# A change to a kernel

A Trainium2 kernel in raw Bass. Each change is traced through the code before it is run; then its result is given, and at the end why.

## The inputs

From the reference program:

~~~python
D_MODEL = 1024
BATCH = 1
SEQ = 128
DEPTH = 2
DEC_BATCH = 1
DEC_SEQ = 512
PAST_LEN = 128
GRID_W = 64
HEAD_DIM = 64
N_BRANCH = 4
BRANCH_DIM = D_MODEL // N_BRANCH
NA_HEADS = BRANCH_DIM // HEAD_DIM
NA_WIN_H = 8
NA_WIN_W = 16
NA_QCOLS = 16
NA_KCOLS = 32
SWA_Q_HEADS = BRANCH_DIM // HEAD_DIM
SWA_KV_HEADS = 2
SWA_WINDOW = 128
SWA_BLOCK = 128
FNET_GROUPS = 4
FNET_GROUP_DIM = BRANCH_DIM // FNET_GROUPS
DIFF_HEADS = 4
DIFF_V_DIM = BRANCH_DIM // DIFF_HEADS
DIFF_QK_DIM = DIFF_V_DIM // 2
D_FF = ((-(-8 * D_MODEL // 3)) + 255) // 256 * 256
Q_BLOCK = 128
ROPE_BASE = 10000.0
NORM_EPS = 1e-6
NEG_INF = -1e30
NA_W = NA_HEADS * HEAD_DIM
SWA_QW = SWA_Q_HEADS * HEAD_DIM
SWA_KW = SWA_KV_HEADS * HEAD_DIM
FNET_W = FNET_GROUPS * FNET_GROUP_DIM
DIFF_QKW = DIFF_HEADS * 2 * DIFF_QK_DIM
DIFF_VW = DIFF_HEADS * DIFF_V_DIM
SPLIT_SIZES = (NA_W, NA_W, NA_W, SWA_QW, SWA_KW, SWA_KW, FNET_W, DIFF_QKW, DIFF_QKW, DIFF_VW)
kernel_name = "hybrid_flow_prefix_step"
~~~

The reference program's inputs, by name, type and shape:

~~~text
x_prompt: float32 [1, 128, 1024]
x_sample: float32 [1, 512, 1024]
cache_na_kv: float32 [1, 2, 2, 128, 4, 64]
cache_swa_kv: float32 [1, 2, 2, 128, 2, 64]
cache_diff_kv: float32 [1, 2, 2, 128, 4, 64]
c: float32 [1, 1024]
c_ctx: float32 [1024]
norm1_g: float32 [2, 1024]
norm2_g: float32 [2, 1024]
ada_w: float32 [2, 1024, 6144]
ada_b: float32 [2, 6144]
w_in: float32 [2, 1024, 2304]
na_rpb: float32 [2, 4, 15, 31]
swa_sink: float32 [2, 4]
diff_lambda: float32 [2, 4, 32]
diff_subln_g: float32 [2, 64]
w_branch: float32 [2, 4, 256, 1024]
w_gate: float32 [2, 1024, 4096]
b_gate: float32 [2, 4096]
w_o: float32 [2, 1024, 1024]
w_ffn_in: float32 [2, 1024, 5632]
w_ffn_out: float32 [2, 2816, 1024]
final_norm_g: float32 [1024]
~~~

## The kernel

This version passes the check below. Parts that the changes do not touch are left out, as marked.

~~~python
from contextlib import ExitStack
import math
import numpy as np
import concourse.bass as bass
from concourse import mybir
F32 = mybir.dt.float32
F32R = mybir.dt.float32r
ALU = mybir.AluOpType
ACT = mybir.ActivationFunctionType
AX = mybir.AxisListType
P = 128
DM = 1024
KD = DM // P
NCTX, NLAT = 128, 512
T = NCTX + NLAT
TH = T // 2
TILES = T // P
L = 2
DFF = 2816
HD = 64
GRID_W = 64
PAST = 128
KEYS = NLAT + PAST
EPS = 1e-6
SC_HEAD = HD ** -0.5
LOWEST = -3.0e38
SC_DIFF = 32 ** -0.5
NA_Q, SWA_Q, DIFF_Q, NA_K, DIFF_K, SWA_K = 0, 2, 4, 6, 8, 10
IN_A, IN_B = 10, 8
QK = IN_A + 1
V_NA, V_SWA, V_DIFF = 0, 256, 384
NBR = 4
FA, FB = 12, 10
N_GATE = KD * NBR
SLOTS = (IN_A + IN_B, N_GATE, KD, 2 * FA, KD, 2 * FB, KD)
SLOT0 = [sum(SLOTS[:i]) for i in range(8)]
CHUNKS = (IN_A + IN_B, 2 * N_GATE, KD, 2 * FA, KD, 2 * FB, KD)
D0 = [sum(CHUNKS[:i]) // 2 for i in range(8)]
UNITS = (KD, KD + 2, KD, KD, FA, KD, FB)
PER_SLOT = SLOT0[7] // 2
PER_DR = D0[7]
W_IN, GATE, W_O, FF_A, OUT_A, FF_B, OUT_B = range(7)
ADA_A, ADA_B = 0, 48
AG_E, AG_L = 2, 4
ROUNDS = 2 * (AG_E + AG_L)
MODS_LATE, MODS_EARLY = 768, 832
def groups_in(l):
    return (0, 1, 2) if l == 0 else (1, 2)
NV_TM = IN_B - 1
NS = NLAT // 2 + 1
PAIRS = [("na", t, c) for t in (None, 0, 1, 2, 3) for c in range(2)] + \
        [("swa", t, c) for t in (None, 0, 1, 2, 3) for c in range(2)] + \
        [("df", t, h) for t in (None, 0, 1, 2, 3) for h in range(4)]
NP = len(PAIRS)
F_OF = [sum(1 if k == "df" else 2 for k, _, _ in PAIRS[:p]) for p in range(NP + 1)]
NF = F_OF[NP]
BRANCH_ORDER = (2, 0, 1, 3)
STEPS = KD + 2
TURN_NA, TURN_SWA, TURN_DF = 11, 21, NP
def step_order():
    first = NBR * KD - KD
    jobs = [[(n, k) for k in range(STEPS)] for n in range(N_GATE)]
    order = [step for n in range(first) for step in jobs[n]]
    order += jobs[first][:KD] + jobs[first + 1][:KD] + jobs[first][KD:] + jobs[first + 1][KD:]
    return order + [step for n in range(first + 2, N_GATE) for step in jobs[n]]
def fill_plan():
    order, at, fill = step_order(), 0, {}
    def take(p, place, n):
        nonlocal at
        fill[p, place] = order[at:at + n]
        at += n
# ... lines 72 to 87 left out
FILL = fill_plan()
def gates_in(p, place):
    return [n for n, k in FILL.get((p, place), ()) if k == KD - 1]
def ups_in(p, place):
    return [n for n, k in FILL.get((p, place), ()) if k == STEPS - 1]
def ups_of(p):
    return [n for place in "axbz" for n in ups_in(p, place)]
def starts_in(p):
    return [n for place in "faxbz" for n, k in FILL.get((p, place), ()) if k == 0]
def job(n):
    b, kd = BRANCH_ORDER[n // KD], n % KD
    return b, kd, NBR * kd + b
def span_of(kind, t):
    if t is None:
        return 0, 0
    if kind != "swa":
        return 0, 4
    lo, hi = max(0, t - 1), min(3, t + 1)
    return lo, hi - lo + 1
V_N1, V_N2, V_ADAB, V_BG, V_SINK, V_SUBG, V_LAM, V_LI, NV = 0, 8, 16, 64, 96, 100, 101, 229, 231
C_ID, C_ONE, C_RS, C_RD, C_CB, C_SB, C_C1, C_S1, NCC = [i * P for i in range(9)]
def build(nc, xT, ada, adb, win, wgu, wo, wff, wfa, wfb, vec, cond, fgv, cst, rope, dft, bias, ckT, cvt,
          yT, okT, ovt):
    with ExitStack() as ctx:
        def sem(name):
            return ctx.enter_context(nc.semaphore(name))
        def at(off, name, shape, dt=F32):
            return nc.alloc_sbuf_tensor_at(name, shape, dt, offset=off)
        where = 16512
        def room(size):
            nonlocal where
            where += -(-size // 32) * 32
            return where - -(-size // 32) * 32
        TB = 4 * T
# ... lines 122 to 127 left out
        H = at(b_, "H", [P, 2, KD, T], F32R)
        adae = at(b_, "adae", [P, 2 * AG_E, 4, KD * P])
        V = at(c_, "V", [P, TILES, 640])
        G = at(c_, "G", [P, 2, FA, T], F32R)
        BR = at(e_, "BR", [P, 2, 4, T], F32R)
# ... lines 133 to 139 left out
        prob, sp = at(prob_, "prob", [P, 2, KEYS + 1]), at(sp_, "sp", [P, 2, KEYS + 1])
        cv, bt = at(cv_, "cv", [P, 640]), at(bt_, "bt", [P, 2, KEYS])
        sm = at(prob_, "sm", [P, 4, KD * P])
        smc, smc3, smh = at(c_, "smc", [P, 3, KD * P]), at(pts_, "smc3", [P, 1, KD * P]), at(b_, "smh", [P, 4, KD * P])
        o_ = room(TILES * 256 * 4)
        otm, FU = at(o_, "otm", [P, TILES, 256]), at(o_, "FU", [P, TILES, 256])
        grow = at(room(KD * P * 4), "grow", [P, KD * P])
        tmp = at(room(4 * TB), "tmp", [P, 4, T])
        wst = at(room(2 * FA * P * 4), "wst", [P, 2, FA * P])
        wr = at(room(4 * FA * P * 4), "wr", [P, 2, 2, FA * P], F32R)
        con = at(room(NCC * 4), "con", [P, NCC])
        cds = at(room(KD * 32 * 4), "cds", [P, KD, 32])
        vc = at(room(NV * 4), "vc", [P, NV])
        cd = at(room(KD * 2 * 4), "cd", [P, KD, 2])
        fg = at(room(KD * 4), "fg", [P, KD])
        mod = at(room(48 * 2 * 4), "mod", [P, 48, 2])
        am = at(room(2 * KD * 2 * 4), "am", [P, 2, KD, 2])
        st = at(room(96 * 4), "st", [P, 96])
        assert where <= 229344, where
        nm, rs, rv = st[:, 0:4], st[:, 4:8], st[:, 64:72]
        lam2, neglam, c1 = st[:, 12:14], st[:, 14:15], st[:, 16:18]
        epst = st[:, 18:19]
        rt = st[:, 72:72 + TILES]
        ssq, srt = st[:, 20:40], st[:, 40:60]
        sel = st[:, 80:82]
        xs = nc.dram_tensor("xs", (P, KD, T), F32, kind="Internal").ap()
        lp = [ctx.enter_context(nc.psum_tensor(f"lp{i}", [P, 2, 512], F32)) for i in range(2)]
        ss = [ctx.enter_context(nc.psum_tensor(f"ss{i}", [P, 2, 512], F32)) for i in range(2)]
        sflat = [t[:, :, :].rearrange("p a b -> p (a b)") for t in ss]
        def halves(ap):
            return ap.rearrange("p (h t) -> p h t", h=2)
        ld_x, ld_c, ld_v, ld_cd, ld_r, ld_f = [sem(n) for n in ("ld_x", "ld_c", "ld_v", "ld_cd", "ld_r", "ld_f")]
# ... lines 172 to 175 left out
        grow_out, group_turned = sem("grow_out"), sem("group_turned")
# ... lines 177 to 201 left out
        mods, mod_out = sem("mods"), sem("mod_out")
# ... lines 203 to 210 left out
        SPLITS = (KD, KD, KD, FA, FB)
        SP0 = [sum(SPLITS[:i]) for i in range(6)]
        PER_SPL = SP0[5]
        PER_VF = 1 + KD // 2 + KD
        S_H1, S_MG, S_H2, S_GA, S_GB = range(5)
        HI0, PER_HI = {S_MG: 0, S_GA: KD, S_GB: KD + FA}, KD + FA + FB
        PER_BR = 2 * NBR
        N_DF = sum(1 for k, _, _ in PAIRS if k == "df")
        def odd_h(l, k):
            return l * PER_VF + (k + 1) // 2
        def gate0(l):
            return 1 + l * PER_DR + D0[GATE]
        NHALF = KEYS // 2
        FOUR_AT = 12
        def four_rows(p):
            kind, t, _ = PAIRS[p]
            return kind == "df" and t is not None
        def first_score(p):
            kind, t, c = PAIRS[p]
            return NLAT - NHALF if four_rows(p) else NLAT - span_of(kind, t)[1] * P
        def combs(l, p):
            return l * N_DF + p - (NP - N_DF) + 1
        def behind(l, stage, j, s):
            last = SLOTS[stage] // 2 - 1
            if not isinstance(j, int) or j < last:
                return l, stage, j + 1, s
            return (l, stage + 1, 0, s) if stage < OUT_B else (l + 1, W_IN, 0, s) if l + 1 < L else None
        ident, ones = con[:, C_ID:C_ID + P], con[:, C_ONE:C_ONE + P]
        class Own:
            def __init__(self, eng, s):
                self.eng, self.s, self.n = eng, s, 0
            def mark(self, ins):
                self.n += 1
                ins.then_inc(self.s, 1)
            def wait(self):
                self.eng.wait_ge(self.s, self.n)
            def step(self, ins):
                self.mark(ins)
                self.wait()
        M_BR = 2
        def merged(i, k):
            return BR[:, i, k, :] if k < M_BR else H[:, i, k, :]
        def turn_at(l, c):
            if l and c == 2:
                return 0
            i = c // 4 - 1
            return groups_in(l)[i] if c % 4 == 0 and 0 <= i < len(groups_in(l)) else None
        def rounds_late(l):
            return 2 * AG_E + l * ROUNDS
        def rounds_next(l):
            return rounds_late(l) + 2 * AG_L
        TURNS = [(c, C_RS) for c in (SWA_Q, SWA_Q + 1, SWA_K)] + [(c, C_RD) for c in (DIFF_Q, DIFF_Q + 1, DIFF_K, DIFF_K + 1)]
        block = ctx.enter_context(nc.Block())
        @block.sync
        def _(sy):
# ... lines 266 to 271 left out
            def weight(l, stage, src, j, s, skip=0):
                n = l * PER_SLOT + SLOT0[stage] // 2 + j
                sy.wait_ge(w_lo[s], 1 + n)
                sy.dma_start(wst[:, s, 0:UNITS[stage] * P], src[l, 2 * j + s + skip]).then_inc(ld_w[s], 16)
            def job_weight(l, n):
                s = n % 2
                sy.wait_ge(w_lo[s], 1 + l * PER_SLOT + SLOT0[GATE] // 2 + n // 2)
                sy.dma_start(wst[:, s, 0:UNITS[GATE] * P], wgu[l, job(n)[2]]).then_inc(ld_w[s], 16)
            def quad(l, first, r, n):
                sy.wait_ge(ada_round, n)
                sy.dma_start(sm[:], adb[l, bass.ds(first + 4 * r, 4)].rearrange("c p k -> p c k")).then_inc(ld_m, 16)
# ... lines 283 to 300 left out
            for l in range(L):
# ... lines 302 to 374 left out
                for stage, src in ((OUT_A, wfa), (FF_B, wff), (OUT_B, wfb)):
# ... lines 376 to 388 left out
                    if stage == OUT_A and l + 1 < L:
                        sy.wait_ge(mod_out, AG_L * (l + 1))
                        sy.dma_start(vc[:], vec[l + 1]).then_inc(ld_v, 16)
                if l + 1 < L:
                    for s in range(2):
# ... lines 394 to 406 left out
        def _(pe):
            def product(out, w, act, k, first, last):
                for i, (wi, ai) in enumerate(((0, 0), (0, 1), (1, 0))):
                    for h in range(2):
                        mm = pe.matmul(out[:, h, 0:TH], w[wi], act[:, ai, k, h * TH:(h + 1) * TH],
                                       start=first and i == 0, stop=last and i == 2)
                return mm
            def weight_unit(s, n):
                return [wr[:, s, i, n * P:(n + 1) * P] for i in range(2)]
            def chunk(l, stage, j, s, act, kk, ready=None, halfway=None):
                pe.wait_ge(drained[s], 1 + l * PER_DR + D0[stage] + j)
                for n, k in enumerate(kk):
                    if halfway is not None and n == len(kk) // 2:
                        halfway()
                    if ready is not None:
                        pe.wait_ge(split, l * PER_SPL + SP0[ready] + n + 1)
                    mm = product(lp[s], weight_unit(s, n), BR if stage == W_O and k < M_BR else act, k, n == 0, n == len(kk) - 1)
                mm.then_inc(lin[s], 1)
            def first_pair(l, stage, ready):
                for s in range(2):
                    weights(l, stage, 0, s)
                    pe.wait_ge(drained[s], 1 + l * PER_DR + D0[stage])
                both = 5
                for k, s in [(k, s) for k in range(both) for s in range(2)] + [(k, s) for s in range(2) for k in range(both, KD)]:
                    if s == 0:
                        pe.wait_ge(split, l * PER_SPL + SP0[ready] + k + 1)
                    mm = product(lp[s], weight_unit(s, k), H, k, k == 0, k == KD - 1)
                    if k == KD - 1:
                        mm.then_inc(lin[s], 1)
            def weights(l, stage, j, s):
                pe.wait_ge(w_lo[s], 1 + l * PER_SLOT + SLOT0[stage] // 2 + j + 1)
            def fill(l, p, place):
                for n, k in FILL.get((p, place), ()):
                    s = n % 2
                    if k < KD:
# ... lines 442 to 445 left out
                        if k == KD - 1:
                            mm.then_inc(lin[0], 1)
                    else:
                        if k == KD:
                            pe.wait_ge(drained[1], gate0(l) + n)
                            pe.wait_ge(br_lo, l * PER_BR + 2 * (n // KD) + 2)
                        mm = product(lp[1], weight_unit(s, k), BR, 2 * (n // KD % 2) + k - KD, k == KD, k == STEPS - 1)
                        if k == STEPS - 1:
                            mm.then_inc(lin[1], 1)
            def modulate(rows, units, q):
                for h in range(2):
                    for j in range(4):
                        mm = pe.matmul(rows[32 * j:32 * j + 32, h, :], cds[:, 4 * q + j, :],
                                       units[j][:, h * 512:(h + 1) * 512], start=(q == 0), stop=(q == 1))
                mm.then_inc(ada_round, 1)
            def turn_group(n, col):
                pe.wait_ge(grow_out, n)
                for c in range(KD):
                    mm = pe.matmul(sflat[1][:, col + 2 * c:col + 2 * c + 2], grow[:, c * P:(c + 1) * P], sel,
                                   start=True, stop=True)
                mm.then_inc(group_turned, 1)
            def norm_sum(n):
                pe.wait_ge(ld_c, 16)
                pe.wait_ge(sqs, n)
                for t in range(TILES):
                    mm = pe.matmul(ss[0][:, 0, t:t + 1], sqacc[:, t * P:(t + 1) * P], ones[:, 0:1], start=True, stop=True)
                mm.then_inc(nsum, 1)
            def norm_spread(n):
                for t in range(TILES):
                    pe.wait_ge(diag, n * TILES + t + 1)
                    mm = pe.matmul(sflat[0][:, t * P:(t + 1) * P], ones, rstd[:, t * P:(t + 1) * P], start=True, stop=True)
                mm.then_inc(nbc, 1)
            def unit(p, u):
                kind, t, c = PAIRS[p]
                if kind == "na":
                    return NA_Q + c, NA_K + c, 64 * u, 64, c
                if kind == "swa":
                    return SWA_Q + c, SWA_K, 64 * u, 64, 2
                return DIFF_Q + c // 2, DIFF_K + c // 2, (c % 2) * 64 + 32 * u, 32, 3 + c // 2
            def scores(l, p):
# ... lines 486 to 498 left out
                if four_rows(p):
# ... lines 500 to 505 left out
                    for u in range(2):
                        _, _, r, m, _ = unit(p, u)
                        r = (r + HD) % P
                        pe.matmul(sflat[u][:, NLAT:NLAT + NHALF], qk[r:r + m, NA_Q + c // 2, q0:q0 + P],
                                  qk[r:r + m, NA_K + c // 2, 0:NHALF], start=True, stop=True).then_inc(s_ready, 1)
                    return
                if n:
# ... lines 513 to 523 left out
            def turn_probs(l, p):
                kind, t, c = PAIRS[p]
                _, n = span_of(kind, t)
                for u in range(F_OF[p + 1] - F_OF[p]):
                    if kind == "df":
                        pe.wait_ge(s_comb, combs(l, p))
                    else:
                        pe.wait_ge(s_exp, 2 * (l * NP + p) + u + 1)
                    for j in range(4 - n, 5):
                        mm = pe.transpose(sflat[u][:, j * P:(j + 1) * P], prob[:, u, j * P:(j + 1) * P], ident)
                    mm.then_inc(t_done, 1)
            def values(l, p):
                kind, t, c = PAIRS[p]
                lo, n = span_of(kind, t)
                for u in range(F_OF[p + 1] - F_OF[p]):
# ... lines 539 to 545 left out
                    for j in range(4 - n, 5):
                        val = V[:, 0, v0:v0 + HD] if t is None else \
                            cv[:, v0:v0 + HD] if j == 4 else V[:, 1 + lo + j - (4 - n), v0:v0 + HD]
                        mm = pe.matmul(sflat[f % 2][:, KEYS:KEYS + HD], pts[:, f % 2, j * P:(j + 1) * P], val,
                                       start=(j == 4 - n), stop=(j == 4))
                    mm.then_inc(pv_done, 1)
            def turn_branch(l, p):
                for c in range(2):
                    for t in range(TILES):
                        mm = pe.transpose(sflat[c][:, t * P:(t + 1) * P], otm[:, t, c * P:(c + 1) * P], ident)
                    mm.then_inc(bt_done, 1)
            quads = [0, 0]
            def four(t):
                return [t[:, j, :] for j in range(4)]
            def quad_in(i, parts=1):
                quads[i] += parts
                pe.wait_ge((ld_m, ld_m2)[i], 16 * quads[i])
            pe.wait_ge(cond_wide, 1)
            for l in range(L):
                if l == 0:
                    for g in range(AG_E):
                        for q in range(2):
                            pe.wait_ge(ld_a[2 * g + q], 16)
                            modulate(lp[g], four(adae[:, 2 * g + q]), q)
                        if g == 0:
                            norm_sum(KD)
                            norm_spread(0)
                            turn_group(1, MODS_EARLY)
                    turn_group(2, MODS_EARLY + 2 * KD)
                else:
                    pe.wait_ge(mods, 2 * l + 1)
                    quad_in(0)
                    modulate(ss[1], four(sm), 0)
                    norm_sum(l * 2 * KD + KD)
                    quad_in(1)
# ... lines 581 to 583 left out
                for c in range(IN_A + IN_B):
                    s = c % 2
                    g = turn_at(l, c)
                    def turn_late():
                        if AG_L * l + g:
                            pe.wait_ge(mod_out, AG_L * l + g)
                        if c > IN_A + 1:
                            pe.wait_ge(v_out, l * NV_TM + c - 1 - IN_A)
                        turn_group(late + g + 1, MODS_LATE + 2 * KD * g)
                    if c == 0:
                        first_pair(l, W_IN, S_H1)
                    elif c > 1:
                        weights(l, W_IN, c // 2, s)
                        chunk(l, W_IN, c // 2, s, H, range(KD), halfway=turn_late if g is not None else None)
                    if c > IN_A:
                        j, b = c - 1 - IN_A, (c - 1) % 2
                        pe.wait_ge(drained[b], 1 + l * PER_DR + (c - 1) // 2 + 1)
                        if l * NV_TM + j:
                            pe.wait_ge(v_out, l * NV_TM + j)
                        pe.wait_ge(mod_out, AG_L * l + AG_L - (1 if c >= 4 * len(groups_in(l)) else 2))
                        for t in range(TILES):
                            mm = pe.transpose(sflat[1][:, t * P:(t + 1) * P], tmp[:, 2 + b, t * P:(t + 1) * P], ident)
                        mm.then_inc(turned, 1)
                    if c % 2 and c < 4 * len(groups_in(l)):
                        quad_in(0)
                        modulate(ss[0], four(sm), c // 2 % 2)
                pe.wait_ge(mod_out, AG_L * (l + 1) - 1)
                pe.wait_ge(ld_d, 16 * (l + 1))
                for c in range(2):
# ... lines 613 to 617 left out
                    for i in range(2):
                        mm = pe.matmul(ss[c][:, i, NLAT - P:NLAT], FU[:, 0, c * P:(c + 1) * P],
                                       con[:, C_C1 + i * P:C_C1 + (i + 1) * P], start=True, stop=True)
                    mm.then_inc(f1, 1)
                for s in range(2):
                    pe.wait_ge(drained[s], gate0(l))
# ... lines 624 to 629 left out
                for c in range(2):
                    for i in range(2):
                        mm = pe.matmul(ss[0][:, c, NLAT - P:NLAT], con[:, C_CB + i * P:C_CB + (i + 1) * P], ftp[:, c, i, :],
                                       start=(i == 0), stop=(i == 1))
                mm.then_inc(f3, 1)
                for p in range(NP + 1):
                    if p:
                        turn_probs(l, p - 1)
                    fill(l, p, "a")
                    if 1 <= p <= len(TURNS):
                        pe.wait_ge(pt_out, l * NF + F_OF[p - 1] + 1)
                        n = p - 1
                        pe.matmul(ss[0][:, 0, :], con[:, TURNS[n][1]:TURNS[n][1] + P], qk[:, TURNS[n][0], NCTX:T],
                                  start=True, stop=True).then_inc(rot, 1)
                    if p in (TURN_NA, TURN_SWA):
                        pe.wait_ge(pt_out, l * NF + F_OF[p])
# ... lines 646 to 671 left out
                for ff, out, inner in ((FF_A, OUT_A, S_GA), (FF_B, OUT_B, S_GB)):
                    if ff == FF_A and l + 1 < L:
                        for r in range(2 * AG_E):
                            if r == 0:
                                first_pair(l, ff, S_H2)
                            with pe.Fori(max(3 * r, 1), 3 * r + 3) as j:
                                for s in range(2):
                                    weights(l, ff, j, s)
                                    chunk(l, ff, j, s, H, range(KD))
                            if r == 0:
                                turn_group(late + AG_L, MODS_LATE + 2 * KD * (AG_L - 1))
                            if r % 2 == 0 and r:
                                turn_group(rounds_next(l) // 2 + r // 2, MODS_EARLY + 2 * KD * (r // 2 - 1))
                            quad_in(0)
                            modulate(ss[0], four(sm), r % 2)
                    else:
                        if ff == FF_A:
                            first_pair(l, ff, S_H2)
                            with pe.Fori(1, 3) as j:
                                for s in range(2):
                                    weights(l, ff, j, s)
                                    chunk(l, ff, j, s, H, range(KD))
                            turn_group(late + AG_L, MODS_LATE + 2 * KD * (AG_L - 1))
                        with pe.Fori(3 if ff == FF_A else 0, SLOTS[ff] // 2) as j:
                            for s in range(2):
                                weights(l, ff, j, s)
                                chunk(l, ff, j, s, H, range(KD))
                    if ff == FF_B and l + 1 < L:
                        pe.wait_ge(mod_out, AG_L * (l + 1))
                        turn_group(rounds_next(l) // 2 + AG_E, MODS_EARLY + 2 * KD * (AG_E - 1))
                    with pe.Fori(0, KD // 2) as j:
                        for s in range(2):
                            weights(l, out, j, s)
                            chunk(l, out, j, s, G, range(UNITS[out]), ready=None if s else inner)
            norm_sum(L * 2 * KD + KD)
            norm_spread(2 * L)
        @block.scalar
        def _(act):
            own = Own(act, a_own)
            def root(n):
                act.wait_ge(nsum, n)
                act.activation(rt, ss[0][:, 0, 0:TILES], ACT.Sqrt, bias=epst, scale=1.0 / DM).then_inc(nrt, 1)
            def weight_hi(at):
# ... lines 715 to 724 left out
                else:
                    act.wait_ge(lin[s], 1 + l * PER_DR + D0[stage] + j)
                act.activation(wr[:, s, 0, 0:w], wst[:, s, 0:w], ACT.Copy).then_inc(w_hi[s], 1)
            def jobs_hi(l, jobs):
                for n in jobs:
                    weight_hi(behind(l, GATE, n // 2, n % 2))
            def h_hi_part(l, k):
                if k % 2 == 0:
                    act.wait_ge(norm_x, l * 2 * KD + k + 1)
                    act.activation(xn[:, k, 0:NCTX], xn[:, k, 0:NCTX], ACT.Identity, bias=mod[:, k, 0:1],
                                   scale=am[:, 0, k, 0:1])
                    own.step(act.activation(xn[:, k, NCTX:T], xn[:, k, NCTX:T], ACT.Identity,
                                            bias=mod[:, k, 1:2], scale=am[:, 0, k, 1:2]))
                else:
                    act.wait_ge(v_f, odd_h(l, k))
                act.activation(H[:, 0, k, :], xn[:, k, :], ACT.Copy).then_inc(h_hi, 1)
            def gate_tanh(l, jobs):
                for n in jobs:
                    act.wait_ge(lin[0], gate0(l) + n + 1)
                    act.wait_ge(drained[1], gate0(l) + n - 1)
                    i = V_BG + job(n)[2]
                    act.activation(halves(tmp[:, 2 + n % 2, :]), lp[0][:, :, 0:TH], ACT.Tanh,
                                   bias=vc[:, i:i + 1], scale=0.5).then_inc(drained[0], 1)
            def exps(l, p):
                kind, t, c = PAIRS[p]
# ... lines 750 to 766 left out
            def probs_out(l, p):
                kind, t, c = PAIRS[p]
                lo = NLAT - span_of(kind, t)[1] * P
                for u in range(F_OF[p + 1] - F_OF[p]):
                    f = F_OF[p] + u
                    act.wait_ge(t_done, l * NF + f + 1)
                    if l * NF + f >= 2:
                        act.wait_ge(pv_done, l * NF + f - 1)
                    act.activation(pts[:, f % 2, lo:KEYS], sflat[u][:, lo:KEYS], ACT.Copy).then_inc(pt_out, 1)
            def branch_hi(l, i, gain=1.0):
                for c in range(2):
                    act.wait_ge(bt_done, l * 6 + 2 * (i - 1) + c + 1)
                    act.activation(BR[:, 0, 2 * (i % 2) + c, :], sflat[c][:, 0:T], ACT.Copy, scale=gain).then_inc(br_hi, 1)
            act.wait_ge(ld_cd, 16)
            own.step(act.activation(tmp[:, 2, 0:2 * KD], cd[:, :, :].rearrange("p k c -> p (k c)"), ACT.Silu))
# ... lines 782 to 785 left out
            def root_table():
                act.activation(st[:, 84:85], epst, ACT.Sqrt)
# ... lines 788 to 790 left out
                    act.wait_ge(sqs, k - 1)
                act.activation(tmp[:, 2 + k % 2, :], x[:, k, :], ACT.Square).then_inc(sq, 1)
            def grow_copy(rows, n):
                act.wait_ge(ada_round, 2 * n)
                if n >= 2:
                    act.wait_ge(group_turned, n - 1)
                act.activation(grow[:], rows[:, :, :].rearrange("p a b -> p (a b)"), ACT.Copy).then_inc(grow_out, 1)
            for l in range(L):
                act.wait_ge(ld_v, 16 * (l + 1))
                if l == 0:
                    grow_copy(lp[0], 1)
                act.wait_ge(sqs, l * 2 * KD + KD)
                root(l * 2 + 1)
                act.wait_ge(nbc, l * 2 + 1)
                act.activation(rstd[:], sflat[0][:, 0:T], ACT.Copy).then_inc(nrs, 1)
                if l == 0:
                    for s in range(2):
# ... lines 808 to 837 left out
                act.activation(ft[:, 0, :, 0:NS], ss[0][:, :, 0:NS], ACT.Copy)
                act.activation(ftp[:, 0, :, :], ss[0][:, :, NLAT - P:NLAT], ACT.Copy).then_inc(f2, 1)
                act.wait_ge(f3, l + 1)
                for c in range(2):
                    act.activation(fs[:, c, :], ss[1][:, c, 0:NS], ACT.Copy, scale=(NLAT * HD) ** -0.5).then_inc(f_sin, 1)
                for c in range(2):
                    act.wait_ge(f4, 2 * l + c + 1)
                    act.activation(BR[:, 0, c, :], tmp[:, c, :], ACT.Copy).then_inc(br_hi, 1)
                for p in range(NP + 1):
                    if p:
# ... lines 848 to 864 left out
                def merged_hi(kk):
                    for k in kk:
                        act.wait_ge(v_f, l * PER_VF + 1 + KD // 2 + k + 1)
                        act.activation(merged(0, k), mg[:, k, :], ACT.Copy, scale=0.5).then_inc(a_hi, 1)
# ... lines 869 to 878 left out
                def squares(stage, j, sq0):
                    for s in range(2):
                        act.wait_ge(drained[s], 1 + l * PER_DR + D0[stage] + j + 1)
                        act.wait_ge(sqs, sq0 + 2 * j + s - 1)
                        act.activation(tmp[:, 2 + s, :], x[:, 2 * j + s, :], ACT.Square).then_inc(sq, 1)
                        weight_hi(behind(l, stage, j, s))
# ... lines 885 to 898 left out
                    def hidden(i, s):
                        act.wait_ge(lin[0], 1 + l * PER_DR + D0[ff] + i + 1)
                        act.activation(halves(tmp[:, 2 + s, :]), lp[0][:, :, 0:TH], ACT.Silu).then_inc(drained[0], 1)
                        weight_hi(behind(l, ff, i, 0))
                        weight_hi(behind(l, ff, i, 1))
                        act.wait_ge(drained[1], 1 + l * PER_DR + D0[ff] + i + 1)
                        act.activation(G[:, 0, i, :] if isinstance(i, int) else G[:, 0, bass.ds(i, 1), :]
                                       .rearrange("p a t -> p (a t)"), tmp[:, s, :], ACT.Copy).then_inc(a_hi, 1)
# ... lines 907 to 918 left out
                        def next_weights(j):
                            for s in range(2):
                                weight_hi(behind(l, OUT_A, j, s))
# ... lines 922 to 931 left out
        def _(ve):
            own = Own(ve, v_own)
            def rstd_of(n):
                ve.wait_ge(nrt, n)
                own.step(ve.reciprocal(rt, rt))
                for t in range(TILES):
                    ve.tensor_scalar(rstd[:, t * P:(t + 1) * P], ident, rt[:, t:t + 1], None, ALU.mult).then_inc(diag, 1)
                ve.wait_ge(nbc, n)
            def sum_square(n, k2):
                ve.wait_ge(sq, n)
                ve.tensor_tensor(sqacc[:], sqacc[:], tmp[:, 2 + k2, :], ALU.add).then_inc(sqs, 1)
                ve.wait_ge(sqs, n)
            def normalised(k, over_rms):
                ve.tensor_tensor(xn[:, k, :], x[:, k, :], over_rms, ALU.mult).then_inc(norm_x, 1)
            def odd(l, k):
                ve.wait_ge(norm_x, l * 2 * KD + k + 1)
                for a, b, c in ((0, NCTX, 0), (NCTX, T, 1)):
                    m = ve.tensor_scalar(xn[:, k, a:b], xn[:, k, a:b], am[:, 0, k, c:c + 1],
                                         mod[:, k, c:c + 1], ALU.mult, ALU.add)
                m.then_inc(v_f, 1)
            def weight_lo(at):
                if at is None:
                    return
                l, stage, j, s = at
                n = l * PER_SLOT + SLOT0[stage] // 2 + j
                w = UNITS[stage] * P
                ve.wait_ge(w_hi[s], n + 1)
                ve.tensor_tensor(wr[:, s, 1, 0:w], wst[:, s, 0:w], wr[:, s, 0, 0:w].bitcast(F32), ALU.subtract).then_inc(w_lo[s], 1)
            def jobs_lo(l, jobs):
                for n in jobs:
                    weight_lo(behind(l, GATE, n // 2, n % 2))
            def h_lo_part(l, k):
                ve.wait_ge(h_hi, l * 2 * KD + k + 1)
                ve.tensor_tensor(H[:, 1, k, :], xn[:, k, :], H[:, 0, k, :].bitcast(F32), ALU.subtract).then_inc(split, 1)
            def gains(which, scale, gain, n):
                for c in range(2):
                    m = ve.scalar_tensor_tensor(out=am[:, which, :, c], in0=mod[:, scale:scale + KD, c], scalar=1.0,
                                                in1=vc[:, gain:gain + KD], op0=ALU.add, op1=ALU.mult)
                m.then_inc(mods, 1)
                ve.wait_ge(mods, n)
            def residual(l, stage, j, s, gate):
                ve.wait_ge(lin[s], 1 + l * PER_DR + D0[stage] + j + 1)
                k = 2 * j + s
                for a, b, c in ((0, NCTX, 0), (NCTX, TH, 1), (TH, T, 1)):
                    h = a // TH
                    m = ve.scalar_tensor_tensor(out=x[:, k, a:b], in0=lp[s][:, h, a - h * TH:b - h * TH],
                                                scalar=mod[:, gate + 2 * j + s, c:c + 1], in1=x[:, k, a:b],
                                                op0=ALU.mult, op1=ALU.add)
                m.then_inc(drained[s], 1)
            def modulation(first, n, turned_groups, col, read=None):
                ve.wait_ge(group_turned, turned_groups)
                for c in range(2):
                    m = ve.tensor_tensor(mod[:, first:first + n, c], sflat[1][:, col + c:col + 2 * n:2],
                                         vc[:, V_ADAB + first:V_ADAB + first + n], ALU.add)
                if read is None:
                    own.step(m)
                else:
                    m.then_inc(read, 1)
            def merge(l, jobs):
                for n in jobs:
# ... lines 992 to 996 left out
                    if not first:
                        own.wait()
                    if last and kd:
                        ve.wait_ge(v_f, l * PER_VF + 1 + KD // 2 + kd)
                    ve.scalar_tensor_tensor(out=halves(mg[:, kd, :] if first else tmp[:, 1, :]), in0=gate, scalar=1.0, in1=up,
                                            op0=ALU.add, op1=ALU.mult).then_inc(drained[1], 1)
                    if not first:
                        ve.wait_ge(drained[1], gate0(l) + n + 1)
# ... lines 1005 to 1009 left out
            def maxima(l, p):
# ... lines 1011 to 1013 left out
                for u in range(2):
# ... lines 1015 to 1023 left out
                    if kind == "swa" and not n:
                        own.step(ve.tensor_copy(sp[:, u, lo:KEYS], S[:, lo:KEYS]))
                        ve.tensor_reduce(mx, sp[:, u, lo:KEYS + 1], AX.X, ALU.max, negate=True).then_inc(s_pre, 1)
                    elif kind == "swa" or (kind == "na" and n):
                        if kind == "na":
# ... lines 1029 to 1041 left out
            def rotate(l, n):
                ve.wait_ge(rot, l * len(TURNS) + n + 1)
                ve.tensor_tensor(tmp[:, 0, 0:NLAT], ss[0][:, 0, :], rp[n >= 3][:, 1, :], ALU.mult).then_inc(rot_read, 1)
            def rotated(l, n):
                c = TURNS[n][0]
                ve.wait_ge(rot_read, l * len(TURNS) + n + 1)
                own.step(ve.tensor_tensor(tmp[:, 1, 0:NLAT], qk[:, c, NCTX:T], rp[n >= 3][:, 0, :], ALU.mult))
                ve.tensor_tensor(qk[:, c, NCTX:T], tmp[:, 0, 0:NLAT], tmp[:, 1, 0:NLAT], ALU.add).then_inc(roped, 1)
                ve.wait_ge(roped, l * len(TURNS) + n + 1)
            def sums(l, p):
                kind, t, c = PAIRS[p]
                lo = NLAT - span_of(kind, t)[1] * P
                g = 2 * (l * NP + p)
                q, q8 = g % 4, g % 8
                ve.wait_ge(s_exp, g + 2)
                own.step(ve.reciprocal(rv[:, q8:q8 + 2], rs[:, q:q + 2]))
                if kind == "df":
                    own.step(ve.scalar_tensor_tensor(out=c1[:, 0:1], in0=rs[:, q:q + 1], scalar=neglam,
                                                     in1=rv[:, q8 + 1:q8 + 2], op0=ALU.mult, op1=ALU.mult))
                    ve.scalar_tensor_tensor(out=prob[:, 0, lo:KEYS], in0=prob[:, 1, lo:KEYS], scalar=c1[:, 0:1],
                                            in1=prob[:, 0, lo:KEYS], op0=ALU.mult, op1=ALU.add).then_inc(s_comb, 1)
            def outputs(l, p):
                kind, t, c = PAIRS[p]
                g = 2 * (l * NP + p)
                for u in range(F_OF[p + 1] - F_OF[p]):
# ... lines 1067 to 1071 left out
                    ve.wait_ge(pv_done, l * NF + f + 1)
                    ve.tensor_scalar(to, sflat[f % 2][:, KEYS:KEYS + HD], rv[:, q8:q8 + 1], None, ALU.mult).then_inc(o_out, 1)
                    if kind == "df":
                        i = tile * 4 + h
# ... lines 1076 to 1082 left out
            def branch_lo(l, i, gain=None):
                for c in range(2):
                    ve.wait_ge(br_hi, l * PER_BR + 2 * i + c + 1)
                    hi, lo = BR[:, 0, 2 * (i % 2) + c, :].bitcast(F32), BR[:, 1, 2 * (i % 2) + c, :]
                    if gain is None:
                        m = ve.tensor_tensor(lo, sflat[c][:, 0:T], hi, ALU.subtract)
                    else:
                        m = ve.scalar_tensor_tensor(out=lo, in0=sflat[c][:, 0:T], scalar=gain, in1=hi,
                                                    op0=ALU.mult, op1=ALU.subtract)
                    m.then_inc(br_lo, 1)
            def early(l):
                ve.wait_ge(ld_v, 16 * (l + 1))
                modulation(0, KD * AG_E, AG_E + l * (AG_E + AG_L), MODS_EARLY)
                gains(0, 8, V_N1, 2 * l + 1)
            ve.memset(epst, EPS)
            ve.memset(cds[:], 0.0).then_inc(cond_ready, 1)
            own.step(ve.memset(sqacc[:], 0.0))
            ve.wait_ge(ld_c, 16)
            own.step(ve.tensor_reduce(sel, ident.rearrange("p (j r) -> p r j", j=4)[:, 0:2, :], AX.X, ALU.add))
            for k in range(KD):
                sum_square(k + 1, k % 2)
            for l in range(L):
                ve.wait_ge(ld_v, 16 * (l + 1))
                ah = l * PER_HI
                late = AG_E + l * (AG_E + AG_L)
# ... lines 1108 to 1119 left out
                        odd(l, k)
                    if k >= 2:
                        h_lo_part(l, k - 2)
                for c in range(IN_A + IN_B):
                    g = turn_at(l, c)
                    if g is not None:
                        modulation(KD * (AG_E + g), KD, late + g + 1, MODS_LATE + 2 * KD * g, mod_out)
                        if g == 2:
                            ve.wait_ge(mod_out, AG_L * l + g + 1)
                            gains(1, 32, V_N2, 2 * l + 2)
                    if c > IN_A:
                        j = c - 1 - IN_A
                        ve.wait_ge(turned, l * NV_TM + j + 1)
                        to = V[:, :, j * P:(j + 1) * P] if j < 5 else FU[:, :, (j - 5) * P:(j - 4) * P]
                        ve.tensor_copy(to, sflat[1][:, 0:T].rearrange("p (t c) -> p t c", t=TILES)).then_inc(v_out, 1)
                    weight_lo(behind(l, W_IN, c // 2, c % 2))
                for i in range(2):
# ... lines 1137 to 1184 left out
                def merged_lo(kk):
                    for k in kk:
                        ve.wait_ge(a_hi, ah + HI0[S_MG] + k + 1)
                        ve.scalar_tensor_tensor(out=merged(1, k), in0=mg[:, k, :], scalar=0.5, in1=merged(0, k).bitcast(F32),
                                                op0=ALU.mult, op1=ALU.subtract).then_inc(split, 1)
# ... lines 1190 to 1200 left out
                def outer(stage, j, gate, sq0):
                    for s in range(2):
                        residual(l, stage, j, s, gate)
                        if sq0 is not None:
                            sum_square(sq0 + 2 * j + s + 1, s)
                        weight_lo(behind(l, stage, j, s))
# ... lines 1207 to 1210 left out
                for k in range(KD + 2):
# ... lines 1212 to 1218 left out
                    if k == KD + 1:
                        own.wait()
                    if k >= 2:
                        ve.wait_ge(h_hi, (l * 2 + 1) * KD + k - 1)
# ... lines 1223 to 1227 left out
                for ff, out, n, f0, sg in ((FF_A, OUT_A, FA, 0, S_GA), (FF_B, OUT_B, FB, FA, S_GB)):
                    def hidden(i, s):
                        weight_lo(behind(l, ff, i, 0))
                        ve.wait_ge(lin[1], 1 + l * PER_DR + D0[ff] + i + 1)
                        ve.wait_ge(drained[0], 1 + l * PER_DR + D0[ff] + i + 1)
                        ve.tensor_tensor(halves(tmp[:, s, :]), lp[1][:, :, 0:TH], halves(tmp[:, 2 + s, :]), ALU.mult)\
                            .then_inc(drained[1], 1)
                        weight_lo(behind(l, ff, i, 1))
                        ve.wait_ge(drained[1], 1 + l * PER_DR + D0[ff] + i + 1)
                        ve.wait_ge(a_hi, ah + HI0[sg] + i + 1)
                        g = [G[:, h, i, :] if isinstance(i, int) else G[:, h, bass.ds(i, 1), :].rearrange("p a t -> p (a t)")
                             for h in range(2)]
                        ve.tensor_tensor(g[1], tmp[:, s, :], g[0].bitcast(F32), ALU.subtract).then_inc(split, 1)
                    with ve.Fori(0, n // 2 - 1) as j:
                        for s in range(2):
                            hidden(2 * j + s, s)
                    for s in range(2):
                        hidden(n - 2 + s, s)
                    if ff == FF_A:
                        g = AG_L - 1
                        modulation(KD * (AG_E + g), KD, late + AG_L + (l + 1 < L), MODS_LATE + 2 * KD * g, mod_out)
                        ve.wait_ge(mod_out, AG_L * (l + 1))
                    sq0 = l * 2 * KD + 2 * KD if out == OUT_B else None
                    if out == OUT_B and l + 1 < L:
                        early(l + 1)
                    with ve.Fori(0, KD // 2 - 1) as j:
                        outer(out, j, 40, sq0)
# ... lines 1255 to 1266 left out
    rows, cols = np.arange(NLAT) // GRID_W, np.arange(NLAT) % GRID_W
# ... lines 1268 to 1288 left out
def biases(rpb):
    tok = np.arange(NLAT)
    r, c = tok // GRID_W, tok % GRID_W
    cs = np.clip(c - 8, 0, GRID_W - 16)
    dr = r[None, :] - r[:, None] + 7
    dc = c[None, :] - c[:, None] + 15
    valid = (c[None, :] >= cs[:, None]) & (c[None, :] < cs[:, None] + 16)
    out = np.zeros((L, 5, NLAT, KEYS), np.float32)
    out[:, :4, :, :NLAT] = np.where(valid, rpb[:, :, dr, np.clip(dc, 0, 30)], np.float32(-1e30))
    out[:, 4, :, :NLAT] = np.where(np.abs(tok[None, :] - tok[:, None]) <= 128, 0, -1e30).astype(np.float32)
    return np.ascontiguousarray(out.reshape(L, 5, 4, P, KEYS).transpose(0, 2, 1, 3, 4))
def tiles(w):
    *lead, k, m = w.shape
    w = w.reshape(*lead, k // P, P, m // P, P)
    n = len(lead)
    w = w.transpose(*range(n), n + 2, n + 1, n, n + 3)
    return np.ascontiguousarray(w.reshape(*lead, m // P, P, k))
def kernel(**inputs):
    import concourse.bacc as _bacc
    from concourse.bass_utils import run_bass_kernel_spmd as _run
    I = {k: np.asarray(v) for k, v in inputs.items()}
    f4 = np.float32
    def col(v):
        return np.swapaxes(v.reshape(*v.shape[:-1], -1, P), -1, -2)
    x = np.concatenate([I["x_prompt"][0], I["x_sample"][0]], 0)
    A = {"xT": np.ascontiguousarray(x.T.reshape(KD, P, T).transpose(1, 0, 2))}
# ... lines 1315 to 1335 left out
    A["vec"] = np.ascontiguousarray(np.concatenate(
        [col(I["norm1_g"]), col(I["norm2_g"]), col(I["ada_b"]), bg, rep(I["swa_sink"]), col(np.tile(I["diff_subln_g"], 2)),
# ... lines 1338 to 1349 left out
    args = [nc.dram_tensor(n, a.shape, mybir.dt.from_np(a.dtype), kind="ExternalInput").ap() for n, a in A.items()]
    for n, shape in (("yT", (P, KD, T)), ("okT", (L, P, 5, NCTX)), ("ovt", (L, NCTX, 640))):
        args.append(nc.dram_tensor(n, shape, F32, kind="ExternalOutput").ap())
# ... lines 1353 to 1362 left out
~~~

## The check

Each version is built for the chip and then run in the instruction-level simulator with its race detector on. The run must end, and the outputs must be finite and agree with the reference within bounds. A version can fail by a data race, a semaphore race, a deadlock, NaN or inf, wrong values, a read of memory that it has not written, or a refusal by the build. The simulator fills memory that was never written with NaN and refuses most reads of bytes that still belong to an earlier tile.

## Change 1, to the kernel above

~~~diff
--- before.py
+++ after.py
@@ -43,7 +43,7 @@
 ADA_A, ADA_B = 0, 48
 AG_E, AG_L = 2, 4
 ROUNDS = 2 * (AG_E + AG_L)
-MODS_LATE, MODS_EARLY = 768, 832
+MODS_LATE, MODS_EARLY = 768, 512
 def groups_in(l):
     return (0, 1, 2) if l == 0 else (1, 2)
 NV_TM = IN_B - 1
@@ -143,7 +143,8 @@
         smc, smc3, smh = at(c_, "smc", [P, 3, KD * P]), at(pts_, "smc3", [P, 1, KD * P]), at(b_, "smh", [P, 4, KD * P])
         o_ = room(TILES * 256 * 4)
         otm, FU = at(o_, "otm", [P, TILES, 256]), at(o_, "FU", [P, TILES, 256])
-        grow = at(room(KD * P * 4), "grow", [P, KD * P])
+        GQ = KD * P // 4
+        grow = at(room(GQ * 4), "grow", [P, GQ])
         tmp = at(room(4 * TB), "tmp", [P, 4, T])
         wst = at(room(2 * FA * P * 4), "wst", [P, 2, FA * P])
         wr = at(room(4 * FA * P * 4), "wr", [P, 2, 2, FA * P], F32R)
@@ -161,7 +162,6 @@
         epst = st[:, 18:19]
         rt = st[:, 72:72 + TILES]
         ssq, srt = st[:, 20:40], st[:, 40:60]
-        sel = st[:, 80:82]
         xs = nc.dram_tensor("xs", (P, KD, T), F32, kind="Internal").ap()
         lp = [ctx.enter_context(nc.psum_tensor(f"lp{i}", [P, 2, 512], F32)) for i in range(2)]
         ss = [ctx.enter_context(nc.psum_tensor(f"ss{i}", [P, 2, 512], F32)) for i in range(2)]
@@ -453,16 +453,15 @@
                         if k == STEPS - 1:
                             mm.then_inc(lin[1], 1)
             def modulate(rows, units, q):
-                for h in range(2):
+                for k in range(4):
                     for j in range(4):
-                        mm = pe.matmul(rows[32 * j:32 * j + 32, h, :], cds[:, 4 * q + j, :],
-                                       units[j][:, h * 512:(h + 1) * 512], start=(q == 0), stop=(q == 1))
+                        mm = pe.matmul(rows[32 * j:32 * j + 32, 0, 0:GQ], cds[:, 4 * q + k, :], units[k][:, j * GQ:(j + 1) * GQ],
+                                       start=(q == 0 and k == 0), stop=(q == 1 and k == 3))
                 mm.then_inc(ada_round, 1)
             def turn_group(n, col):
                 pe.wait_ge(grow_out, n)
-                for c in range(KD):
-                    mm = pe.matmul(sflat[1][:, col + 2 * c:col + 2 * c + 2], grow[:, c * P:(c + 1) * P], sel,
-                                   start=True, stop=True)
+                for h in range(2):
+                    mm = pe.transpose(sflat[1][:, col + h * P:col + h * P + P], grow[:, h * P:h * P + P], ident)
                 mm.then_inc(group_turned, 1)
             def norm_sum(n):
                 pe.wait_ge(ld_c, 16)
@@ -571,7 +570,7 @@
                             norm_sum(KD)
                             norm_spread(0)
                             turn_group(1, MODS_EARLY)
-                    turn_group(2, MODS_EARLY + 2 * KD)
+                    turn_group(2, MODS_EARLY + 32 * KD)
                 else:
                     pe.wait_ge(mods, 2 * l + 1)
                     quad_in(0)
@@ -589,7 +588,7 @@
                             pe.wait_ge(mod_out, AG_L * l + g)
                         if c > IN_A + 1:
                             pe.wait_ge(v_out, l * NV_TM + c - 1 - IN_A)
-                        turn_group(late + g + 1, MODS_LATE + 2 * KD * g)
+                        turn_group(late + g + 1, MODS_LATE)
                     if c == 0:
                         first_pair(l, W_IN, S_H1)
                     elif c > 1:
@@ -679,9 +678,9 @@
                                     weights(l, ff, j, s)
                                     chunk(l, ff, j, s, H, range(KD))
                             if r == 0:
-                                turn_group(late + AG_L, MODS_LATE + 2 * KD * (AG_L - 1))
+                                turn_group(late + AG_L, MODS_LATE)
                             if r % 2 == 0 and r:
-                                turn_group(rounds_next(l) // 2 + r // 2, MODS_EARLY + 2 * KD * (r // 2 - 1))
+                                turn_group(rounds_next(l) // 2 + r // 2, MODS_EARLY + 32 * KD * (r // 2 - 1))
                             quad_in(0)
                             modulate(ss[0], four(sm), r % 2)
                     else:
@@ -691,14 +690,14 @@
                                 for s in range(2):
                                     weights(l, ff, j, s)
                                     chunk(l, ff, j, s, H, range(KD))
-                            turn_group(late + AG_L, MODS_LATE + 2 * KD * (AG_L - 1))
+                            turn_group(late + AG_L, MODS_LATE)
                         with pe.Fori(3 if ff == FF_A else 0, SLOTS[ff] // 2) as j:
                             for s in range(2):
                                 weights(l, ff, j, s)
                                 chunk(l, ff, j, s, H, range(KD))
                     if ff == FF_B and l + 1 < L:
                         pe.wait_ge(mod_out, AG_L * (l + 1))
-                        turn_group(rounds_next(l) // 2 + AG_E, MODS_EARLY + 2 * KD * (AG_E - 1))
+                        turn_group(rounds_next(l) // 2 + AG_E, MODS_EARLY + 32 * KD * (AG_E - 1))
                     with pe.Fori(0, KD // 2) as j:
                         for s in range(2):
                             weights(l, out, j, s)
@@ -794,7 +793,7 @@
                 act.wait_ge(ada_round, 2 * n)
                 if n >= 2:
                     act.wait_ge(group_turned, n - 1)
-                act.activation(grow[:], rows[:, :, :].rearrange("p a b -> p (a b)"), ACT.Copy).then_inc(grow_out, 1)
+                act.activation(grow[:], rows[:, 0, 0:GQ], ACT.Copy).then_inc(grow_out, 1)
             for l in range(L):
                 act.wait_ge(ld_v, 16 * (l + 1))
                 if l == 0:
@@ -978,11 +977,17 @@
                                                 scalar=mod[:, gate + 2 * j + s, c:c + 1], in1=x[:, k, a:b],
                                                 op0=ALU.mult, op1=ALU.add)
                 m.then_inc(drained[s], 1)
+            def channels(ap):
+                return ap.rearrange("p (j h) -> p j h", h=2)
+            def turned_rows(col):
+                return sflat[1][:, col:col + GQ].rearrange("p (h j r) -> p j h r", h=2, j=4)
             def modulation(first, n, turned_groups, col, read=None):
                 ve.wait_ge(group_turned, turned_groups)
-                for c in range(2):
-                    m = ve.tensor_tensor(mod[:, first:first + n, c], sflat[1][:, col + c:col + 2 * n:2],
-                                         vc[:, V_ADAB + first:V_ADAB + first + n], ALU.add)
+                for g in range(n // KD):
+                    for c in range(2):
+                        k0 = first + g * KD
+                        m = ve.tensor_tensor(channels(mod[:, k0:k0 + KD, c]), turned_rows(col + g * GQ)[:, :, :, c],
+                                             channels(vc[:, V_ADAB + k0:V_ADAB + k0 + KD]), ALU.add)
                 if read is None:
                     own.step(m)
                 else:
@@ -1098,7 +1103,6 @@
             ve.memset(cds[:], 0.0).then_inc(cond_ready, 1)
             own.step(ve.memset(sqacc[:], 0.0))
             ve.wait_ge(ld_c, 16)
-            own.step(ve.tensor_reduce(sel, ident.rearrange("p (j r) -> p r j", j=4)[:, 0:2, :], AX.X, ALU.add))
             for k in range(KD):
                 sum_square(k + 1, k % 2)
             for l in range(L):
@@ -1123,7 +1127,7 @@
                 for c in range(IN_A + IN_B):
                     g = turn_at(l, c)
                     if g is not None:
-                        modulation(KD * (AG_E + g), KD, late + g + 1, MODS_LATE + 2 * KD * g, mod_out)
+                        modulation(KD * (AG_E + g), KD, late + g + 1, MODS_LATE, mod_out)
                         if g == 2:
                             ve.wait_ge(mod_out, AG_L * l + g + 1)
                             gains(1, 32, V_N2, 2 * l + 2)
@@ -1245,7 +1249,7 @@
                         hidden(n - 2 + s, s)
                     if ff == FF_A:
                         g = AG_L - 1
-                        modulation(KD * (AG_E + g), KD, late + AG_L + (l + 1 < L), MODS_LATE + 2 * KD * g, mod_out)
+                        modulation(KD * (AG_E + g), KD, late + AG_L + (l + 1 < L), MODS_LATE, mod_out)
                         ve.wait_ge(mod_out, AG_L * (l + 1))
                     sq0 = l * 2 * KD + 2 * KD if out == OUT_B else None
                     if out == OUT_B and l + 1 < L:
~~~

### Trace

1. Diff, in order.
- `MODS_EARLY` 832 → 512: a column base in `sflat[1]` (ss[1], 1024 fp32, bank 0 = 0–511, bank 1 = 512–1023).
- `grow` [P,1024] → [P,256] (`GQ`), so later SBUF allocations slide down.
- `sel` removed.
- `modulate`: 16 matmuls, row group j holds channels 256j..256j+255, accumulated over k and q, in bank 0 of `rows` only.
- `turn_group`: two 128×128 transposes, 256 columns written instead of 16.
- Calls: early group 2 goes to 512+256=768, and every late group to 768.
- `grow_copy` reads `rows[:, 0, 0:GQ]`.
- `modulation` reads the turned block through `turned_rows`/`channels`, per group of eight.
- The DVE `tensor_reduce` into `sel` is gone.

2. Does the arithmetic survive? Previously row group j held chunk 4q+j times `units[j]`, summed over q, and `sel` added the four row groups. Now `cds[:, 4q+k, :]` meets `units[k]`, for all eight chunks, and each row group holds a complete sum for its own quarter. Columns j·256..j·256+255 of a 1024-wide unit end at 1024 for j=3. The contraction is the same, and the old cross-row sum has no work left.

3. Are the accumulate flags right? With k outermost, q=0,k=0 issues four starts, j=0..3, to output partitions 0, 32, 64, 96. The Trainium skill's PSUM page says a start clears the written bits of the bank over only the quadrants written. So the j=3 start leaves the open groups of j=0..2 alone, and k=1..3 and q=1 add. Does anything start in that bank between q=0 and q=1? In the input loop, q=0 falls at c=1 and q=1 at c=3. Between them `chunk` writes `lp` and turns write `ss[1]`, while the rows are `ss[0]`. At the start of layer 1 the rows are `ss[1]` and `norm_sum` writes `ss[0]`. Nothing intervenes in the printed lines.

4. Layout. `grow[32j+r, h*128+p]` is channel 256j+128h+p for condition r. The transpose puts it on partition p, column col+128h+32j+r. `turned_rows` splits `(h j r)` with h=2, j=4, r=32 and orders it p j h r; indexing c gives [P,4,2]. `channels` splits eight into `(j h)`, h=2, so k=2j+h, which is channel 128(2j+h)+p. First k=0: column col+c. Middle k=3: j=1,h=1, column col+160+c. Last k=7: j=3,h=1, column col+224+c. These match.

5. Operands. Transposes have a [128,128] fp32 input from SBUF, an fp32 PSUM output and `ident`. One 256-column block lies in one bank: 512–767 or 768–1023. The DVE add has one PSUM input and one SBUF input, dim 0 stepping partitions, and two short free dims. Unused columns of `cds` come from `ve.memset(cds[:], 0.0)`, so all 128 rows of `grow` are finite and written: four row groups of 32. The steps raise no legality question.

6. Who makes `ident` ready for PE's new read? The first turn, `turn_group(1, MODS_EARLY)`, follows `norm_sum(KD)`, which does `pe.wait_ge(ld_c, 16)`. The deleted reduce carried no wait except its own `v_own` step; `ve.wait_ge(ld_c, 16)` stays. `sqacc` still has its own step before `sum_square`. No printed user of `sel` remains.

7. Does the first late turn overwrite early group 2 before DVE reads it? In layer 0, g=0 at c=4, `AG_L * l + g` is 0, so `turn_late` has no mod_out wait. Both use 768–1023, which is new: formerly they were disjoint. PE reached c=4 after `first_pair(W_IN, S_H1)`, which waits `split` up to 8. The printed `h_lo_part` raises `split` from `H` built on `xn`, which `mod` and `am` scale (`odd` and `h_hi_part`). `mod` comes from the early modulation, whose last add is waited by `own.step(m)`, and `gains` waits `mods`. The call for layer 0 is left out, but the data chain cannot run without it. Earlier adds precede the last on a strict-FIFO VectorE. This reuse is ordered.

8. Late groups among themselves. Layer 0: g=1 at c=8 waits mod_out 1, and g=2 at c=12 waits 2. Group 3's turn in FF_A comes after `pe.wait_ge(mod_out, AG_L * (l + 1) - 1)`, that is 3. Layer 1: g=0 at c=2 waits 4, g=1 at c=4 waits 5, g=2 at c=8 waits 6, then 7. Each mod_out increment sits on the last DVE read of the preceding block. Single buffering is covered.

9. Do value transposes over columns 0–639 touch live blocks? They write 512–639 for c=11..17. The early block there was consumed before `split`. For late readers in the same bank, c=11 in layer 0 waits mod_out 2; c=12 waits 3. The turn at c=12 first waits `v_out` 1, so DVE has left the bank. In layer 1, c=11 waits 7. Attention's 640–703 values sit between these phases: the next early turn is inside FF_A, after the attention outputs have passed through the merge and the second norm to `S_H2`.

10. Next-layer early groups. At r=2 PE turns group 7 into 512–767 while group 6 waits at 768. Could DVE read group 6 while PE writes the same bank? `modulation` waits `late + AG_L + 1` = 7, so it starts after that turn. The last turn, group 8, goes to 768 after `pe.wait_ge(mod_out, AG_L * (l + 1))` = 4, when group 6 has been read. `early(1)` waits 2+6 = 8 and reads 512 and 768 as g=0,1. At layer 1, `pe.wait_ge(mods, 2 * l + 1)` = 3 precedes the modulate on `ss[1]`. Layer 1's own group 12 is followed by no printed PE write to `ss[1]` before the end.

11. Is `grow` or `rows` overwritten early? ACT's copy waits `ada_round` 2n and `group_turned` n−1. PE turns a group, thereby waiting `grow_out` n, before the next q=0 into `ss[0]`: at c=4 before c=5, and at r=2 before that round's modulate. The copy's 256 columns are exactly the columns modulate writes. Counts are unchanged: one ada_round per call, one group_turned per turn.

12. Space: `grow` falls from 4096 to 1024 bytes, and its successors use `room`, so they move together at 32-byte multiples. The omitted part of the layer-1 opening and the group 3 modulate cannot be checked, though their waits are not edited.

13. Weighing: the riskiest new access is the shared block 768–1023, early group 2 then late group 0 without a mod_out wait. `pe.wait_ge(split, ...)` in `first_pair` closes it. The bank-1 write at r=2 is closed by the `+ (l + 1 < L)` in the DVE wait. No fault remains, so the version is expected to pass; the remaining doubt lies in unseen lines.

Verdict before the run: it passes the check (chance of passing: 88 in 100).

### Result

The version passed the check.

## Why change 1 passed

A near version failed with a data race:

~~~text
PsumBankConflict: PSUM bank conflict (core 0): PE WRITE(ss1) and the earlier PE WRITE(ss1) both use PSUM bank 7, partitions 0-31, and nothing orders them: the earlier instruction is PE instruction #44 and engine PE is only synchronized with PE instructions through #37. PSUM collision: two Tensor Engine matmuls from different row tiles (stationary operands at SBUF partitions 0 and 32, tiling mode 32x128) write the same PSUM bank quadrant (partitions 0-127 and 0-127) without ordering. The PE array runs different row tiles of one tiling mode concurrently; on trn2 this is NRT error 1004 (PSUM_COLLISION) at 4 or more fp32 columns per matmul and silently wrong sums at 1-2 columns.
[cut]
~~~

From that version to this one:

~~~diff
--- before.py
+++ after.py
@@ -461,7 +461,6 @@
             def turn_group(n, col):
                 pe.wait_ge(grow_out, n)
-                for c in range(KD):
-                    j = slice(32 * (c // 2), 32 * (c // 2) + 32)
-                    mm = pe.transpose(sflat[1][:, col + 32 * c:col + 32 * c + 32], grow[j, c % 2 * P:c % 2 * P + P], ident[j, j])
+                for h in range(2):
+                    mm = pe.transpose(sflat[1][:, col + h * P:col + h * P + P], grow[:, h * P:h * P + P], ident)
                 mm.then_inc(group_turned, 1)
             def norm_sum(n):
@@ -979,9 +978,15 @@
                                                 op0=ALU.mult, op1=ALU.add)
                 m.then_inc(drained[s], 1)
+            def channels(ap):
+                return ap.rearrange("p (j h) -> p j h", h=2)
+            def turned_rows(col):
+                return sflat[1][:, col:col + GQ].rearrange("p (h j r) -> p j h r", h=2, j=4)
             def modulation(first, n, turned_groups, col, read=None):
                 ve.wait_ge(group_turned, turned_groups)
-                for c in range(2):
-                    m = ve.tensor_tensor(mod[:, first:first + n, c], sflat[1][:, col + c:col + 32 * n - 31 + c:32],
-                                         vc[:, V_ADAB + first:V_ADAB + first + n], ALU.add)
+                for g in range(n // KD):
+                    for c in range(2):
+                        k0 = first + g * KD
+                        m = ve.tensor_tensor(channels(mod[:, k0:k0 + KD, c]), turned_rows(col + g * GQ)[:, :, :, c],
+                                             channels(vc[:, V_ADAB + k0:V_ADAB + k0 + KD]), ALU.add)
                 if read is None:
                     own.step(m)
~~~

The easiest place to break was the new transpose in `turn_group`. The kept line is `pe.transpose(sflat[1][:, col + h * P:col + h * P + P], grow[:, h * P:h * P + P], ident)`. Each of its two transposes takes all 128 partitions of `grow`, so both use the same, full set of array rows and there are no separate row tiles to run concurrently.

The near version took `grow[j, ...]` with `j = slice(32 * (c // 2), 32 * (c // 2) + 32)`. Its eight transposes started at partitions 0, 0, 32, 32, 64, 64, 96, 96 and all wrote `sflat[1]` on 128 output partitions in one bank. The message names stationary operands at partitions 0 and 32 in mode 32x128. The pair is likely c=1 and c=2, the first neighbours with different j.

The deciding rule stands in the message, and the Trainium skill's PSUM page agrees: different row tiles may not access one bank at the same time, and software must order them. Separate columns do not help.

`modulate` also splits the array, but by output partitions `32 * j`. Those are column tiles on disjoint quadrants, which the same page allows. The unmodified kernel was protected because it multiplied full 128-row slices of `grow` by `sel`.

On a chip. No chip run of this version is shown, and a pass in the simulator leaves that open.

The trace in hindsight. The forecast was right. The recount agrees: column 160 for k=3 and 224 for k=7, `mod_out` waits 1, 2, 3 and then 4 to 7, turned groups 6, 7, 8 and 12, `c=11..17` for the value transposes.

Step 7, on the reuse of 768–1023, carried the pass. Step 5 checked the transposes' shape, dtype and bank but not their row tile, so the hazard that the near run exposed was never raised; the version avoids it through the full-height operand that step 5 describes.

Steps 7 and 12 leaned on left-out lines: layer 0's early call, the layer 1 opening and the modulate of group 3. The pass settles those doubts for the checker.

To carry over. When a change cuts a TensorE operand into 32-partition slices, or joins them, check whether neighbouring instructions with different start partitions write the same PSUM bank and quadrant without a wait between them; different columns do not separate them.
